# A change to a kernel

A Trainium2 kernel in raw Bass. Each change is traced through the code before it is run; then its result is given, and at the end why.

## The inputs

From the reference program:

~~~python
D_MODEL = 1024
BATCH = 1
SEQ = 256
DEPTH = 2
CHUNK = 64
N_META = 16
Q_BLOCK = 128
PAD = Q_BLOCK - N_META
N_A_LAYERS = DEPTH // 2
N_B_LAYERS = DEPTH - N_A_LAYERS
RMS_EPS = 1e-6
GN_EPS = 1e-5
ROPE_THETA = 10000.0
MASK_VALUE = -1e30
RET_HEADS = 4
RET_QK_DIM = D_MODEL // RET_HEADS
RET_V_DIM = 2 * D_MODEL // RET_HEADS
RET_IN = 2 * RET_HEADS * RET_QK_DIM + 2 * RET_HEADS * RET_V_DIM
MLA_HEADS = 8
MLA_NOPE = 128
MLA_ROPE = 64
MLA_V = 128
MLA_Q_RANK = 768
MLA_KV_RANK = 512
FFN_HIDDEN = ((8 * D_MODEL + 3 * 256 - 1) // (3 * 256)) * 256
DEPTH_2 = 1
H_A = 8
HD_A = 64
W_A = H_A * HD_A
MOBA_BLOCK = 256
MOBA_TOPK = 3
Q_CHUNK = 64
NUM_BUCKETS = 32
MAX_EXACT = NUM_BUCKETS // 2
MAX_DISTANCE = 128
H_B = 4
HD_B = 128
W_B = H_B * HD_B
CONV_K = 4
DN_CHUNK = 64
N_GROUPS = 4
EXPERTS_PER_GROUP = 8
TOPK_IN_GROUP = 2
D_FF_EXPERT = 256
D_IN = 3 * W_A + 4 * W_B + 2 * H_B + 2 * D_MODEL
N_MOD = 6
EPS = 1e-6
NEG = -1e30
_drawn_inputs = setup_inputs
def setup_inputs(seed=0):
    out = dict(first_inputs(seed))
    for name, value in second_inputs(seed + 1).items():
        if name != "x":
            out[name + "_2"] = value
    return out
def setup_inputs(seed=0):
    import zlib
    import numpy as np
    out = dict(_drawn_inputs(seed))
    spreads = {}
    factors = {'norm_mix_g': 3.749,
     'norm_ffn_g': 4.391,
     'ret_gn_g': 8.0,
     'mla_norm_kv_g': 8.0,
     'mla_kv_a_norm_g': 8.0,
     'mla_q_a_norm_g': 8.0,
     'rel_bias_2': 3.152,
     'final_norm_w_2': 7.78,
     'norm1_w_2': 8.0,
     'norm2_w_2': 4.781,
     'b_mod_2': 3.458,
     'onorm_w_2': 8.0,
     'b_rg_2': 8.0,
     'b_re_2': 23.304}
    for name, (base, spread) in spreads.items():
        noise = np.random.default_rng([zlib.crc32(name.encode()), seed]).standard_normal(out[name].shape)
        drawn = base * np.exp(spread * noise) if base else spread * noise
        out[name] = jnp.asarray(drawn.astype(out[name].dtype))
    for name, factor in factors.items():
        out[name] = (out[name] * factor).astype(out[name].dtype)
    return out
~~~

## The kernel

This version passes the check below. Parts that the changes do not touch are left out, as marked.

~~~python
from contextlib import ExitStack
import numpy as np
import concourse.bass as bass
from concourse import mybir
F32 = mybir.dt.float32
F32R = mybir.dt.float32r
ALU = mybir.AluOpType
ACT = mybir.ActivationFunctionType
AX = mybir.AxisListType.X
P = 128
D = 1024
DT = D // P
META, SEQ = 16, 256
# ... lines 14 to 16 left out
CHUNK = 64
RMS_EPS, GN_EPS = 1e-6, 1e-5
NEG = -1e30
RH, RDK, RDV = 4, 256, 512
MH, NOPE, ROPE = 8, 128, 64
# ... lines 22 to 28 left out
NG, EPG, EF = 4, 8, 256
NE = NG * EPG
BUCKETS = 32
CAP = 64
PAIRS = NE // 2
# ... lines 34 to 36 left out
UB = 8
UNIT = UB * P
SLOTS = 12
BANKS = 4
# ... lines 41 to 49 left out
TAB = {}
_at = 0
SC_W = T0 + SEQ + P
MLA_W = (META + P) + T0
MOBA_W = P + SEQ
for _name, _n in [("cos_r", T0), ("sin_r", T0), ("decay", RH * SC_W), ("cos_m", T0), ("sin_m", T0), ("mask", MLA_W),
                  ("ident", P), ("ones", P), ("upto", P), ("chunk", P), ("half0", P), ("half1", P),
                  ("level", 6 * P), ("bucket", 512), ("iota", 2 * 8), ("before", P), ("slot", CAP)]:
# ... lines 58 to 60 left out
UNITS = (MODS * D * D + D * (2 * RH * RDK + 2 * RH * RDV) + RH * RDV * D + D * (KVR + P) + D * QR + KVR * MH * 256
         + QR * MH * (NOPE + ROPE) + D * D + 2 * 3 * D * FF
         + D * (3 * 512 + 3 * 512 + 512 + 2 * D) + 2 * 512 * D + D * D + NE * 3 * D * EF) // (P * UNIT)
SPLITS = 4
FFN_UNITS = 3 * D * FF // (P * UNIT)
FFN_FIRST = [(MODS * D * D + D * (2 * RH * RDK + 2 * RH * RDV) + RH * RDV * D) // (P * UNIT)]
# ... lines 67 to 75 stand in the diff
    tab = np.zeros((P, NTAB), f)
    def put(name, a, rows=P):
        tab[:rows, TAB[name]:TAB[name] + a.shape[1]] = a
    def rope(dim):
        inv = f(1.0) / (f(10000.0) ** (np.arange(0, dim, 2, dtype=f) / f(dim)))
        ang = (np.arange(T0, dtype=f)[None, :] * inv[:, None].astype(f)).astype(f).astype(np.float64)
# ... lines 82 to 123 left out
def wide_units(w):
    k, f = w.shape
    b = w.reshape(k // P, P, f // 512, 512).transpose(2, 0, 1, 3).reshape(-1, UB // 4, P, 512)
    return b.transpose(0, 2, 1, 3).reshape(-1, P, UNIT)
def pair_units(a, b):
    k, f = a.shape
    both = np.stack([a.reshape(k, f // P, P), b.reshape(k, f // P, P)], axis=2)
    return narrow_units(both.reshape(k, 2 * f))
def weight_stream(i):
# ... lines 133 to 138 left out
    out = [wide_units(i["w_mod_2"][0]), narrow_units(np.concatenate(qk, axis=1)), wide_units(r[:, 2048:4096]),
           narrow_units(r[:, 4096:]), narrow_units(i["ret_w_o"][0]),
           pair_units(i["ffn_w1"][0], i["ffn_w3"][0]), narrow_units(i["ffn_w2"][0]),
           narrow_units(np.concatenate([kva, kva[:, KVR:]], axis=1)), narrow_units(i["mla_w_q_a"][0]),
           narrow_units(kvb[:, :, 0].reshape(KVR, D)), wide_units(kvb[:, :, 1].reshape(KVR, D)),
           narrow_units(qb[:, :, :NOPE].reshape(QR, D)), narrow_units(qb[:, :, NOPE:].reshape(QR, MH * ROPE)),
           narrow_units(i["mla_w_o"][0]),
           pair_units(i["ffn_w1"][1], i["ffn_w3"][1]), narrow_units(i["ffn_w2"][1]),
           narrow_units(w[:, 1536:3072]), narrow_units(w[:, :1024]), wide_units(w[:, 1024:1536]),
           narrow_units(w[:, 3072:3584]), narrow_units(w[:, 3592:])]
    out.append(narrow_units(np.concatenate([i["w_up_a_2"][0].reshape(512, DT, P), i["w_up_b_2"][0].reshape(512, DT, P)],
                                           axis=0).reshape(D, D)))
    out.append(narrow_units(i["w_out_2"][0]))
# ... lines 152 to 160 stand in the diff
    rep = lambda a: np.broadcast_to(np.asarray(a).reshape(1, -1), (P, np.asarray(a).size))
    conv = i["conv_w_2"][0].reshape(CONV, 12, P).transpose(2, 1, 0).reshape(P, 12 * CONV)
    rows = lambda w: w.reshape(DT, P, -1).transpose(1, 0, 2).reshape(P, -1)
    w36 = np.concatenate([i["w_rg_2"][0], i["w_re_2"][0]], axis=1)
    b36 = np.concatenate([i["b_rg_2"][0], i["b_re_2"][0]])
# ... lines 166 to 171 left out
    return np.concatenate(parts, axis=1)
def build(nc, weights, vectors_in, tables_in, tokens_in, rel_bias, skew, out):
    with ExitStack() as ctx:
        def sb(name, *shape):
            return ctx.enter_context(nc.sbuf_tensor(name, list(shape), F32))
        def sem(name):
            return ctx.enter_context(nc.semaphore(name))
        ring = sb("ring", P, SLOTS, UNIT)
# ... lines 180 to 190 left out
        zero_w = sb("zero_w", P, P)
        rt = sb("rt", P, 640)
# ... lines 193 to 195 left out
            arena = twins.enter_context(nc.sbuf_tensor("arena", [P, 23400], F32))
        hn_lo = ctx.enter_context(nc.sbuf_tensor("hn_low", [P, DT, T0], F32R))
        arena_r = ctx.enter_context(nc.sbuf_tensor("arena_r", [P, 23400], F32R))
        cursor = [0]
        def carve_r(*shape, at=None):
            return carve(*shape, at=at, arena=arena_r)
        def carve(*shape, at=None, arena=arena):
            if at is not None:
                cursor[0] = at
            n = int(np.prod(shape))
            a = arena[:, cursor[0]:cursor[0] + n]
            cursor[0] += n
            assert cursor[0] <= 23400, cursor[0]
            if len(shape) == 2:
                a = a.rearrange("p (a b) -> p a b", a=shape[0])
            return a
# ... lines 212 to 222 left out
        w_hi = carve_r(SPLITS, UNIT, at=23400 - 2 * SPLITS * UNIT)
        w_lo = carve_r(SPLITS, UNIT)
# ... lines 225 to 269 left out
        o_a = carve(4, SEQ, at=delta_at)
        p_a = carve(2, MOBA_W)
        pt_a = carve(1, 3 * P)
        m_up = carve(DT, SEQ)
        up_t = carve(2, SEQ)
# ... lines 275 to 289 stand in the diff
                        ("first1", 2), ("one1", 16), ("le2", 16), ("m2", 2), ("hit2", 16), ("first2", 2), ("one2", 16),
                        ("t_diff", 2), ("t_exp", 2), ("t_sum", 2), ("w1", 2), ("w2", 2), ("ce", 16), ("comb", 64), ("hit", 16),
                        ("used", 64), ("rank", 64), ("most", 1), ("over", 1)]:
            RT[name] = (cur, k)
            cur += k
        def router(name, groups=None):
            a, k = RT[name]
            v = rt[:, a:a + k]
            return v if groups is None else v.rearrange("p (a b) -> p a b", a=groups)
# ... lines 299 to 314 stand in the diff
            return tab[0:rows, TAB[name] + k:TAB[name] + k + n]
        ident, ones = C("ident"), C("ones")
        slot_loaded = [sem(f"slot_loaded{s}") for s in range(SLOTS)]
        unit_begun = sem("unit_begun")
        tile_done = sem("tile_done")
# ... lines 320 to 325 left out
        def S(name):
            if name not in made:
                made[name] = sem(name)
            return made[name]
# ... lines 330 to 365 left out
        def _(sp):
            def load(slot, unit):
                sp.dma_start(ring[:, slot, :], unit).then_inc(slot_loaded[slot], 16)
# ... lines 369 to 371 left out
            with sp.Fori(1, rounds) as r:
                for s in range(SLOTS):
                    sp.wait_ge(unit_begun, (r - 1) * SLOTS + s + 2)
                    load(s, weights[bass.ds(r * SLOTS + s, 1)].rearrange("a p n -> (a p) n"))
            for u in range(rounds * SLOTS, UNITS):
                sp.wait_ge(unit_begun, u - SLOTS + 2)
# ... lines 378 to 380 left out
            first = UNITS - PAIRS * SLOTS
            with sp.If(more > 1):
                with sp.Fori(1, more) as r:
                    with sp.Fori(0, PAIRS) as pair:
                        for s in range(SLOTS):
                            sp.wait_ge(unit_begun, (r * PAIRS + pair) * SLOTS + (first + s - SLOTS + 2))
# ... lines 387 to 393 left out
        def _(pool):
# ... lines 395 to 398 left out
            pool.dma_start(skew, bias_w.unsqueeze(1).to_broadcast([AH, P, 512])).then_inc(S("skew_written"), 16)
# ... lines 400 to 402 left out
            for a in range(AH):
                for off, lo, n in ((255, 0, P), (127, P, SEQ)):
                    pool.dma_start(bias_a[:, a, lo:lo + n],
                                   bass.AP(skew.tensor, a * flat + off, [[511, P], [1, n]])).then_inc(S("bias_loaded"), 16)
            pool.wait_ge(S("bias_loaded"), 16 * 2 * AH)
            def low(layer, n, turn=None):
                count = layer * FFN_UNITS + n + 1
                pool.wait_ge(S("w_hi_ready"), count if turn is None else turn * SLOTS + count)
                nc.gpsimd.tensor_tensor(w_lo[:, n % SPLITS, :], ring[:, (FFN_FIRST[layer] + n) % SLOTS, :],
                                        w_hi[:, n % SPLITS, :], ALU.subtract).then_inc(S("w_lo_ready"), 1)
# ... lines 413 to 420 left out
        def _(pe):
            mm = nc.tensor.matmul
            pos = [0, 0]
            def weight(turn=None, per_turn=0):
# ... lines 425 to 427 left out
                slot = unit % SLOTS
                if place == 0:
                    want = 16 * (unit // SLOTS + 1)
                    pe.wait_ge(slot_loaded[slot], want if turn is None else turn * (16 * per_turn) + want)
                return ring[:, slot, place * P:(place + 1) * P], place == 0
            def narrow(K, moving, cols, ready=None, turn=None, tiles_per_turn=0, rounds_per_turn=0):
# ... lines 434 to 440 left out
                for k in range(K):
                    if ready:
                        ready(k)
                    w, first = weight(turn=turn, per_turn=rounds_per_turn)
# ... lines 445 to 448 left out
            def wide(K, stationary, tiles, ready=None):
# ... lines 450 to 454 left out
                for k in range(K):
                    if ready:
                        ready(k)
                    unit, half = divmod(pos[0] // 4, 2)
                    pos[0] += 4
                    slot = unit % SLOTS
# ... lines 461 to 477 left out
            with pe.Fori(0, MODS * DT // SLOTS) as r:
                for b in range(MOD_GROUPS):
                    pe.wait_ge(S("mod_read"), r * MOD_GROUPS + b + 1)
                    for k in range(DT):
                        slot, part = divmod(b * DT + k, 2)
# ... lines 483 to 510 left out
            for hh in range(RH):
# ... lines 512 to 531 left out
                for d in range(4):
# ... lines 533 to 535 left out
                    dst, col, c0 = bank[t % BANKS], hh * RDV + d * P, 0
# ... lines 537 to 546 left out
            def split_tile(layer, first, K, high, low, cols, ready=None, turn=None):
# ... lines 548 to 552 left out
                for k in range(K):
# ... lines 554 to 561 left out
                    cut = slice(place * P, (place + 1) * P)
                    wh, wl = w_hi[:, n % SPLITS, cut], w_lo[:, n % SPLITS, cut]
                    begun = mm(dst[:, 0:cols], wh, high(k), start=k == 0, stop=False)
# ... lines 565 to 569 left out
            def feed_forward(layer, src, cols):
# ... lines 571 to 573 left out
                first = FFN_FIRST[layer] * UB
                assert pos[0] == first
                high, low = (lambda k: src(hn_hi, k)), (lambda k: src(hn_lo, k))
# ... lines 577 to 628 left out
            def values(tag, j, pv, v_cols, meta, rows, between):
# ... lines 630 to 651 left out
                last = mm(dst[rows, P:SEQ], v[:, o + 1, v_cols], pt[:, 0, SEQ:3 * P], start=False, stop=not meta,
                          skip_group_check=True)
                if meta:
                    pe.wait_ge(S(tag + "_ptm"), j + 1)
                    last = mm(dst[rows, 0:SEQ], v[0:META, 0, v_cols], pt_meta[0:META, 0, :], start=False, stop=True,
                              skip_group_check=True)
# ... lines 658 to 763 left out
            for c in range(4):
                R, tt = CHUNK * (c % 2), c // 2
                rows = slice(R, R + CHUNK)
# ... lines 767 to 825 left out
            for t in range(pos[1] - BANKS, pos[1]):
                wait_stored(pe, t)
            for tt in range(2):
                for k in range(DT):
                    last = nc.tensor.transpose(bank[2 * tt + k // 4][:, (k % 4) * P:(k % 4 + 1) * P],
# ... lines 831 to 837 stand in the diff
            used = router("used", 2)
            mm(bank[4][:, 0:NE], C("before"), used[:, 0, :], start=True, stop=True)
            mm(bank[4][:, NE:2 * NE], C("before"), used[:, 1, :], start=True, stop=False)
            mm(bank[4][:, NE:2 * NE], ones, used[:, 0, :], start=False, stop=True)
            for tt in range(2):
                last = mm(bank[4][:, 2 * NE:3 * NE], ones, used[:, tt, :], start=tt == 0, stop=tt == 1)
# ... lines 844 to 850 stand in the diff
                for k in range(4):
                    for tt in range(2):
                        last = mm(bank[3 * part][:, k * P:(k + 1) * P],
# ... lines 854 to 918 stand in the diff
        def _(act):
            fn = nc.scalar.activation
            act.dma_start(vec[:, :], vectors_in).then_inc(vec_loaded, 16)
            tile = [0]
            def take():
# ... lines 924 to 927 left out
            def norm(name, src, K, cols, width, ready, eps=RMS_EPS):
# ... lines 929 to 934 left out
                fn(rms[:, 0:cols], bank[7][:, 0:cols], ACT.Sqrt, bias=eps_col(eps), scale=1.0 / width).then_inc(rooted, 1)
# ... lines 936 to 938 left out
            fn(small[:, 0:DT], V("c", 0, DT), ACT.Silu).then_inc(S("c_silu"), 1)
            act.wait_ge(slot_loaded[SLOTS // 3], 16)
            act.dma_start(tab[:, :], tables_in).then_inc(tab_loaded, 16)
            act.wait_ge(slot_loaded[SLOTS - 1], 16)
# ... lines 943 to 948 left out
            for g in range(RH):
                for j, (lo, hi) in enumerate(TOK):
                    src, free = take()
                    fn(v_r[0:hi - lo, j, g * RDV:(g + 1) * RDV], src[0:hi - lo, :], ACT.Copy).then_inc(free, 1)
            def gn_root(hh):
                act.wait_ge(S("gn_var"), hh + 1)
                fn(rms[:, :], bank[7][:, 0:T0], ACT.Sqrt, bias=eps_col(GN_EPS), scale=1.0 / RDV).then_inc(S("gn_root"), 1)
# ... lines 956 to 958 left out
            for hh in range(RH):
                if hh:
                    gn_square(hh - 1)
                for t in range(4):
# ... lines 963 to 965 left out
                    fn(gate_r[:, 4 * hh + t, :], src[:, 0:T0], ACT.Silu).then_inc(free, 1)
                for d in range(4):
                    src, free = take()
                    fn(o_r[:, 4 * hh + d, :], src[:, 0:T0], ACT.Copy).then_inc(free, 1)
            gn_square(RH - 1)
            gn_root(RH - 1)
            def high(layer, n, turn=None):
                more = lambda v, per: v if turn is None else turn * per + v
                u = FFN_FIRST[layer] + n
                act.wait_ge(slot_loaded[u % SLOTS], more(16 * (u // SLOTS + 1), 16))
                if n >= SPLITS:
                    act.wait_ge(unit_begun, more(u - SPLITS + 2, SLOTS))
                fn(w_hi[:, n % SPLITS, :], ring[:, u % SLOTS, :], ACT.Copy).then_inc(S("w_hi_ready"), 1)
            def feed_forward(layer, first_tile, cols, src):
# ... lines 980 to 985 left out
                for k in range(DT):
                    act.wait_ge(normed, norm_out[name] + k + 1)
                    x = (lambda a: a[:, k, :]) if layer == 0 else (lambda a: a[:, k, XC])
                    fn(x(hn_hi), x(hn), ACT.Copy).then_inc(S("hn_hi_ready"), 1)
                turns = 2 * FT // SLOTS
                def gate(pair, turn=None):
# ... lines 992 to 994 left out
                    act.wait_ge(S("ff_split"), more(layer * FT + pair + 1, SLOTS // 2))
                    fn(ff_gate[:, pair % 2, 0:cols], bank[t % BANKS][:, 0:cols], ACT.Silu).then_inc(evacuated[t % BANKS], 1)
# ... lines 997 to 1003 left out
            def with_high(layer, first):
                at_unit = [2 * FT + SPLITS]
                def ready(k):
# ... lines 1007 to 1010 left out
                    wait_stored(act, first + k)
# ... lines 1012 to 1015 left out
            for t in range(KVT):
                src, free = take()
                fn(ckv[:, t, :], src[:, 0:T0], ACT.Copy).then_inc(free, 1)
            tile[0] = at["qa"]
            for t in range(QT):
                src, free = take()
                fn(cq[:, t, :], src[:, 0:SEQ], ACT.Copy).then_inc(free, 1)
            norm("ckv", lambda k: ckv[:, k, :], KVT, T0, KVR, lambda k: wait_stored(act, at["kva"] + k))
            norm("cq", lambda k: cq[:, k, :], QT, SEQ, QR, lambda k: wait_stored(act, at["qa"] + k))
            for t in range(MH):
                src, free = take()
                fn(k_m[:, t, :], src[:, 0:T0], ACT.Copy).then_inc(free, 1)
            for g in range(2):
                for j, (lo, hi) in enumerate(TOK):
                    src, free = take()
                    fn(v_m[0:hi - lo, j, g * 512:(g + 1) * 512], src[0:hi - lo, :], ACT.Copy).then_inc(free, 1)
            for t in range(MH):
                src, free = take()
                fn(q_m[:, t, :], src[:, 0:SEQ], ACT.Copy).then_inc(free, 1)
            def attention(tag, heads, probs, parts, stat, pt, store):
                for i in range(heads + 1):
# ... lines 1037 to 1043 left out
                    if i >= 1:
                        j = i - 1
                        act.wait_ge(S(tag + "_turned"), j + 1)
                        fn(pt[:, 0, :], bank[6][:, 0:3 * P], ACT.Copy).then_inc(S(tag + "_pt"), 1)
                        store(j)
            tile[0] = at["am"]
            def mla_store(j):
                src, free = take()
                fn(o_m[:, j, :], src[:, 0:SEQ], ACT.Copy).then_inc(free, 1)
# ... lines 1053 to 1063 left out
            shifted("n1", 0, lambda k: act.wait_ge(normed, norm_out["final"] + k + 1))
# ... lines 1065 to 1071 left out
            def conv_silu(first):
                for t in range(first, first + 4):
                    act.wait_ge(S("conv_done"), t + 1)
                    fn(cb[:, t, :], cb[:, t, :], ACT.Silu).then_inc(S("conv_silu"), 1)
            for t in range(12):
                src, free = take()
                fn(raw_b[:, t, CONV - 1:], src[:, 0:SEQ], ACT.Copy).then_inc(free, 1)
# ... lines 1079 to 1092 left out
            for t in range(8):
                src, free = take()
                fn(q_a[:, t, :], src[:, 0:SEQ], ACT.Copy).then_inc(free, 1)
# ... lines 1096 to 1100 left out
            for t in range(2):
                src, free = take()
                fn(v_a[:, t, :], src[:, :], ACT.Copy).then_inc(free, 1)
            for t in range(BH):
                src, free = take()
                fn(z_b[:, t, :], src[:, 0:SEQ], ACT.Silu).then_inc(free, 1)
            def gate():
# ... lines 1108 to 1134 left out
            for c in range(4):
                act.wait_ge(S("ob_done"), c + 1)
                fn(o_b[:, :, c * CHUNK:(c + 1) * CHUNK], bank[5][:, 0:BH * CHUNK].rearrange("p (a b) -> p a b", a=BH),
                   ACT.Copy).then_inc(S("ob_stored"), 1)
# ... lines 1139 to 1145 left out
            def moba_store(j):
                src, free = take()
                r = slice(AHD * (j % 2), AHD * (j % 2) + AHD)
                fn(o_a[r, j // 2, :], src[r, 0:SEQ], ACT.Copy).then_inc(free, 1)
            attention("moba", AH, p_a, [(0, P), (P, MOBA_W)], lambda i: stats[:, 64 + 8 * i:72 + 8 * i], pt_a, moba_store)
            shifted("n2", 3, lambda k: wait_stored(act, at["wout"] + k))
            act.wait_ge(S("group_diff"), 1)
            fn(router("g_exp"), router("g_diff"), ACT.Exp).then_inc(S("group_exp"), 1)
            act.wait_ge(S("top_diff"), 1)
            fn(router("t_exp"), router("t_diff"), ACT.Exp).then_inc(S("top_exp"), 1)
            for b in range(4):
                act.wait_ge(S("h_turned"), b // 2 + 1)
# ... lines 1158 to 1196 stand in the diff
            norm("final2", lambda k: h[:, k, XC], DT, SEQ, D, lambda k: act.wait_ge(S("moe_added"), k + 1))
        @block.vector
        def _(dve):
            tt_, ts_, stt = nc.vector.tensor_tensor, nc.vector.tensor_scalar, nc.vector.scalar_tensor_tensor
            steps = [0]
# ... lines 1202 to 1215 left out
            def norm_apply(src, dst, gain, K, cols):
                for k in range(K):
                    stt(dst(k), src(k), gain(k), cols, ALU.mult, ALU.mult).then_inc(normed, 1)
# ... lines 1219 to 1238 left out
            for part, gain in ((1, "n1"), (4, "n2")):
                a = mod[:, part * DT:(part + 1) * DT]
                stt(a, a, 1.0, V(gain, 0, DT), ALU.add, ALU.mult).then_inc(S("mod_ready"), 1)
# ... lines 1242 to 1245 left out
            for pair in range(2 * RH):
                t = at["qk"] + 2 * pair
                a, free = take(t)
                if pair:
                    dve.wait_ge(S("roped"), pair)
                tt_(rope_t[:, 0, :], a[:, 0:T0], C("cos_r", 0, T0), ALU.mult)
                tt_(rope_t[:, 1, :], a[:, 0:T0], C("sin_r", 0, T0), ALU.mult).then_inc(free, 1)
                a, free = take(t + 1)
                tt_(rope_t[:, 2, :], a[:, 0:T0], C("sin_r", 0, T0), ALU.mult)
                tt_(rope_t[:, 3, :], a[:, 0:T0], C("cos_r", 0, T0), ALU.mult).then_inc(free, 1)
                wait_stored(dve, t + 1)
                tt_(qk[:, 2 * pair, :], rope_t[:, 0, :], rope_t[:, 2, :], ALU.subtract)
                tt_(qk[:, 2 * pair + 1, :], rope_t[:, 1, :], rope_t[:, 3, :], ALU.add).then_inc(S("roped"), 1)
            def gn_centre(hh):
                dve.wait_ge(S("gn_mean"), hh + 1)
                a = o_r[:, 4 * hh:4 * hh + 4, :]
                stt(a, spread(bank[6][:, 0:T0], 4), -1.0 / RDV, a, ALU.mult, ALU.add).then_inc(S("gn_centred"), 1)
            def gn_apply(hh):
# ... lines 1264 to 1268 left out
                for d in range(4):
                    t = 4 * hh + d
                    wait_stored(dve, at["gate", hh] + d)
                    stt(o_r[:, t, :], o_r[:, t, :], V("gn", t), gate_r[:, t, :], ALU.mult,
                        ALU.mult).then_inc(S("ret_out"), 1)
            for hh in range(RH):
# ... lines 1275 to 1277 left out
                col = TAB["decay"] + hh * SC_W
# ... lines 1279 to 1291 left out
            def feed_forward(layer, cols, src, dst):
                name = f"ffn{layer}"
                norm_scale(name, cols)
                for k in range(DT + 1):
                    if k < DT:
                        stt(dst(hn, k), src(k), V(name, k), rstd[:, 0:cols], ALU.mult, ALU.mult).then_inc(normed, 1)
                    if k:
                        dve.wait_ge(S("hn_hi_ready"), layer * DT + k)
                        tt_(dst(hn_lo, k - 1), dst(hn, k - 1), dst(hn_hi, k - 1), ALU.subtract).then_inc(S("hn_split"), 1)
                first = at[name]
# ... lines 1302 to 1370 left out
            scale = (NOPE + ROPE) ** -0.5
# ... lines 1372 to 1429 left out
            def half(a, j):
# ... lines 1431 to 1489 left out
            for c in range(4):
                R, tt = CHUNK * (c % 2), c // 2
                rows = slice(R, R + CHUNK)
                u = u_tok.rearrange("p (a t) b -> p a t b", t=2)[rows, :, tt, :]
                if c == 0:
                    nc.vector.tensor_copy(vn[rows], u).then_inc(S("vn_ready"), 1)
                else:
                    dve.wait_ge(S("ws_done"), c)
                    tt_(vn[rows], u, psum(4)[rows], ALU.subtract).then_inc(S("vn_ready"), 1)
# ... lines 1499 to 1508 left out
            def ob_norm(j):
                ob = o_b.rearrange("p a b -> p (a b)")
                if j < 4:
                    if j == 0:
                        dve.wait_ge(S("ob_rooted"), 1)
                    part = obsq[:, j * SEQ:(j + 1) * SEQ]
                    nc.vector.reciprocal(part, part).then_inc(S("ob_inverted"), 1)
# ... lines 1516 to 1576 left out
            tt_(router("t_diff"), router("m2"), router("m1"), ALU.subtract).then_inc(S("top_diff"), 1)
# ... lines 1578 to 1593 left out
            for tt in range(2):
                last = tt_(router("used", 2)[:, tt, :].rearrange("p (g e) -> p g e", g=NG),
                           router("hit", 2)[:, tt, :].unsqueeze(1).to_broadcast([P, NG, EPG]),
                           router("g_one", 2)[:, tt, :].unsqueeze(2).to_broadcast([P, NG, EPG]), ALU.mult)
            last.then_inc(S("used_ready"), 1)
            dve.wait_ge(S("used_ready"), 1)
            dve.wait_ge(S("ranked"), 1)
            link(stt(router("rank"), bank[4][:, 0:2 * NE], FAR, router("used"), ALU.add, ALU.mult))
            ts_(router("rank"), router("rank"), FAR, None, ALU.subtract)
            link(red(router("most"), bank[4][:, 2 * NE:3 * NE], AX, ALU.max))
# ... lines 1604 to 1672 stand in the diff
            norm_scale("final2", SEQ)
            norm_apply(lambda k: h[:, k, XC], lambda k: hn[:, k, 0:SEQ], lambda k: V("final2", k), DT, rstd[:, 0:SEQ])
def kernel(**inputs):
    import concourse.bacc as bacc
    from concourse.bass_utils import run_bass_kernel_spmd
    i = {name: np.asarray(a) for name, a in inputs.items()}
    tokens = np.concatenate([i["meta"], i["x"][0]], axis=0)
# ... lines 1680 to 1694 left out
~~~

## The check

Each version is built for the chip and then run in the instruction-level simulator with its race detector on. The run must end, and the outputs must be finite and agree with the reference within bounds. A version can fail by a data race, a semaphore race, a deadlock, NaN or inf, wrong values, a read of memory that it has not written, or a refusal by the build. The simulator fills memory that was never written with NaN and refuses most reads of bytes that still belong to an earlier tile. The race detector takes semaphore waits and drains, with what follows from them, as order. Queue order serves between TensorE's matmuls and transposes, except in the row-tile case below; on another engine it does not order a compute instruction's write after an earlier compute instruction's read, whatever the distance. It also counts as data races, when nothing orders them, two engines on one PSUM bank and 32-partition quadrant, reads included; two matmuls from different row tiles of one tiling mode into one bank and quadrant; and two Pool instructions in which different Q7 cores both read or both write the same 16 partitions, the cores being counted from each operand's start partition. A wait on an engine's compute instruction covers its earlier compute instructions. Most reads of SBUF or PSUM bytes last written under another tensor's name are refused, padding included.

## Change 1, to the kernel above

~~~diff
--- before.py
+++ after.py
@@ -67,9 +67,8 @@
 FFN_FIRST.append(FFN_FIRST[0] + FFN_UNITS + (D * (KVR + P) + D * QR + KVR * MH * 256 + QR * MH * (NOPE + ROPE)
                                              + D * D) // (P * UNIT))
 PAIR_UNITS = 2 * 3 * D * EF // (P * UNIT)
-GATE_UP_UNITS = 2 * PAIR_UNITS // 3
+GATE_UP_UNITS = DT
 EXPERTS_FIRST = UNITS - PAIRS * PAIR_UNITS
-AHEAD = SPLITS - 1
 assert PAIR_UNITS == SLOTS
 def constants():
     f = np.float32
@@ -152,9 +151,10 @@
     gate, up = i["w_e_gate_2"][0].reshape(NE, D, EF), i["w_e_up_2"][0].reshape(NE, D, EF)
     down = i["w_e_down_2"][0].reshape(NE, EF, D)
     for e in range(0, NE, 2):
-        out += [wide_units(np.concatenate([gate[e + j], up[e + j]], axis=1)) for j in range(2)]
-        both = down[e:e + 2].reshape(2, 2, P, 2, 512).transpose(3, 0, 1, 2, 4).reshape(-1, 2, P, 512)
-        out.append(both.transpose(0, 2, 1, 3).reshape(-1, P, UNIT))
+        both = np.stack([np.concatenate([gate[e + j], up[e + j]], axis=1) for j in range(2)])
+        out.append(both.reshape(2, DT, P, 512).transpose(1, 2, 0, 3).reshape(DT, P, UNIT))
+        both = down[e:e + 2].reshape(2, 2, P, 2, 512)
+        out.append(both.transpose(3, 1, 2, 0, 4).reshape(4, P, UNIT))
     return np.concatenate(out, axis=0)
 def vectors(i):
     cols = lambda a: np.asarray(a).reshape(-1, P).T
@@ -275,15 +275,14 @@
         mod_diag = hn[:, :, :].rearrange("p a b -> p (a b)")[:, 0:512].rearrange("p (a b) -> p a b", a=4)
         h_tok = carve(2, D, at=0)
         sel = carve(2, P)
-        sel_w = carve(2, P)
-        sel_t = carve(1, SEQ)
         e_gate = carve(2, P)
         e_act = carve(2, P)
-        e_out = carve(2, 512)
-        e_in_hi, e_in_lo = (carve_r(DT, 3 * CAP) for _ in range(2))
-        act_hi, act_lo = (carve_r(2, 3 * CAP) for _ in range(2))
-        zeroed = arena_r[:, cursor[0] - 2 * (DT + 2) * 3 * CAP:cursor[0]].rearrange("p (a b) -> p a b", b=P)
-        assert cursor[0] <= 23400 - 2 * SPLITS * UNIT
+        e_in = carve(DT, P)
+        act_t = carve(2, P)
+        slot_w = carve(1, 2)[:, 0, 0:1]
+        silu_pad = carve(1, 2)[:, 0, 0:1]
+        sel_t = carve_r(1, SEQ)
+        out_hi, out_lo = (carve_r(2, 512) for _ in range(2))
         RT, cur = {}, 0
         for name, k in [("logits", 2 * 36), ("gmax", 2), ("g_diff", 8), ("g_exp", 8), ("g_sum", 2), ("g_top", 2),
                         ("g_hit", 8), ("g_first", 2), ("g_one", 8), ("prod", 64), ("le", 16), ("m1", 2), ("hit1", 16),
@@ -299,16 +298,14 @@
         comb = router("comb", 2)
         def flat2(a):
             return a.rearrange("p a b -> p (a b)")
-        def two_experts(a, k, n):
-            return a[:, k:k + n, :].rearrange("p a (e c) -> p a e c", e=3)[:, :, 0::2, :]
         SM = dict(c=0, g=16, beta=24, b=40, a=48, sp=56, ea=64, G=72, R=80, H=88, eG=104, eR=112, eH=120, abs=136, bg=144)
         G_COL = [(p % 2) * BH + p // 2 for p in range(2 * BH)]
         def M(name, k=0, n=1):
             return small[:, SM[name] + k:SM[name] + k + n]
         bank = [ctx.enter_context(nc.psum_tensor(f"bank{n}", [P, 512], F32)) for n in range(8)]
-        def gathered(part):
-            return bank[3 * part][:, :].rearrange("p (a e c) -> p a e c", a=4, e=2)
-        turned_act = bank[1][:, SEQ:2 * SEQ].rearrange("p (a e c) -> p a e c", a=2, e=2)
+        SLOT_W = SEQ
+        def turned_act(k, n):
+            return bank[1][:, SEQ + k * P:SEQ + (k + n) * P]
         def V(name, k=0, n=1):
             return vec[:, VEC[name] + k:VEC[name] + k + n]
         def C(name, k=0, n=P, rows=P):
@@ -831,7 +828,7 @@
                                                hn[:, k, tt * P:(tt + 1) * P], ident)
                 last.then_inc(S("h_turned"), 1)
             def zero_bank(b):
-                mm(bank[b][:, :], zero_w[:, :], C("bucket", 0, 512), start=True, stop=False, skip_group_check=True)
+                return mm(bank[b][:, :], zero_w[:, :], C("bucket", 0, 512), start=True, stop=False, skip_group_check=True)
             for b in range(5, 8):
                 zero_bank(b)
             pe.wait_ge(S("used_ready"), 1)
@@ -844,7 +841,7 @@
             last.then_inc(S("ranked"), 1)
             pe.wait_ge(S("h_tok_stored"), 4)
             pe.wait_ge(S("rounds_ready"), 1)
-            zero_bank(4)
+            zero_bank(4).then_inc(S("scattered"), 1)
             def gather(g, part):
                 if part == 0:
                     pe.wait_ge(S("sel_ready"), g + 1)
@@ -854,65 +851,68 @@
                                   h_tok[:, tt, (4 * part + k) * P:(4 * part + k + 1) * P], sel[:, tt, :],
                                   start=tt == 0, stop=tt == 1)
                 last.then_inc(S("gathered"), 1)
+            def turn_selection(g, pair):
+                for tt in range(2):
+                    nc.tensor.transpose(bank[1][:, tt * P:(tt + 1) * P], sel[:, tt, :], ident)
+                for tt in range(2):
+                    col = pair * 2 + (RT["comb"][0] + tt * NE)
+                    last = mm(bank[1][:, SLOT_W:SLOT_W + 2], sel[:, tt, :], rt[:, bass.ds(col, 2)],
+                              start=tt == 0, stop=tt == 1)
+                last.then_inc(S("sel_turned"), 1)
             def scatter(g):
-                pe.wait_ge(S("out_stored_a"), g)
-                pe.wait_ge(S("out_stored_v"), g)
+                pe.wait_ge(S("out_split"), g * 2)
                 pe.wait_ge(S("sel_t_stored"), g)
                 for t in range(DT):
-                    last = mm(bank[4 + t // 2][:, (t % 2) * SEQ:(t % 2 + 1) * SEQ],
-                              e_out[:, t // 4, (t % 4) * P:(t % 4 + 1) * P], sel_t[:, 0, :],
-                              start=False, stop=t % 2 == 1, skip_group_check=True)
+                    cut = slice((t % 4) * P, (t % 4 + 1) * P)
+                    dst = bank[4 + t // 2][:, (t % 2) * SEQ:(t % 2 + 1) * SEQ]
+                    mm(dst, out_hi[:, t // 4, cut], sel_t[:, 0, :], start=False, stop=False, skip_group_check=True)
+                    last = mm(dst, out_lo[:, t // 4, cut], sel_t[:, 0, :], start=False, stop=t % 2 == 1,
+                              skip_group_check=True)
                 return last
-            def expert_unit(g, m, dst, high, low, start, stop):
-                pe.wait_ge(S("e_lo_ready"), g * PAIR_UNITS + (m + 1))
-                for k in range(2):
-                    wh, wl = (a[:, m % SPLITS, k * 512:(k + 1) * 512] for a in (w_hi, w_lo))
-                    begun = mm(dst, high(k), wh, start=start and k == 0, stop=False)
-                    if k == 0:
-                        begun.then_inc(unit_begun, 1)
-                    mm(dst, low(k), wh, start=False, stop=False)
-                    last = mm(dst, high(k), wl, start=False, stop=stop and k == 1)
+            def expert_unit(g, m, dst, x, start, stop):
+                u = EXPERTS_FIRST + m
+                pe.wait_ge(slot_loaded[u % SLOTS], g * 16 + 16 * (u // SLOTS + 1))
+                for e in range(2):
+                    last = mm(dst[e * CAP:(e + 1) * CAP, :], x(e), ring[:, u % SLOTS, e * 512:(e + 1) * 512],
+                              start=start, stop=stop)
+                    if e == 0:
+                        last.then_inc(unit_begun, 1)
                 return last
-            def expert_pair(g, first, final):
-                pe.wait_ge(S("in_split"), g * 2 + 2)
+            def expert_pair(g, pair, first, final):
+                turn_selection(g, pair)
+                pe.wait_ge(S("in_stored"), g * 2 + 2)
+                for m in range(GATE_UP_UNITS):
+                    last = expert_unit(g, m, bank[2], lambda e: e_in[:, m, e * CAP:(e + 1) * CAP], m == 0,
+                                       m == GATE_UP_UNITS - 1)
+                last.then_inc(S("gate_up_done"), 1)
                 if not first:
-                    pe.wait_ge(S("out_stored_a"), g)
-                for m in range(GATE_UP_UNITS):
-                    e, k0 = m // 4, m % 4 * 2
-                    last = expert_unit(g, m, bank[2][:, :], lambda k: e_in_hi[:, k0 + k, e * CAP:e * CAP + P],
-                                       lambda k: e_in_lo[:, k0 + k, e * CAP:e * CAP + P], m == 0, m == GATE_UP_UNITS - 1)
-                last.then_inc(S("gate_up_done"), 1)
+                    scatter(g).then_inc(S("scattered"), 1)
                 if not final:
                     gather(g + 1, 0)
-                if not first:
-                    scatter(g)
-                pe.wait_ge(S("sel_w_ready"), g + 1)
                 pe.wait_ge(S("e_act_ready"), g + 1)
-                for tt in range(2):
-                    nc.tensor.transpose(bank[1][:, tt * P:(tt + 1) * P], sel_w[:, tt, :], ident)
+                pe.wait_ge(S("sel_t_stored"), g + 1)
                 for k in range(2):
-                    last = nc.tensor.transpose(bank[1][:, (2 + k) * P:(3 + k) * P], e_act[:, k, :], ident)
+                    last = nc.tensor.transpose(turned_act(k, 1), e_act[:, k, :], ident)
                 last.then_inc(S("act_turned"), 1)
                 if not final:
                     gather(g + 1, 1)
-                pe.wait_ge(S("act_split"), g + 1)
+                pe.wait_ge(S("act_t_stored"), g + 1)
                 for half in range(2):
-                    if half and not final:
-                        pe.wait_ge(S("in_split"), g * 2 + 4)
-                    for e in range(2):
-                        last = expert_unit(g, GATE_UP_UNITS + 2 * half + e, bank[2 + half][:, :],
-                                           lambda k: act_hi[:, k, e * CAP:e * CAP + P],
-                                           lambda k: act_lo[:, k, e * CAP:e * CAP + P], e == 0, e == 1)
+                    if not final:
+                        pe.wait_ge(S("in_stored"), g * 2 + 3 + half)
+                    for k in range(2):
+                        last = expert_unit(g, GATE_UP_UNITS + 2 * half + k, bank[3 * half],
+                                           lambda e: act_t[:, k, e * CAP:(e + 1) * CAP], k == 0, k == 1)
                     last.then_inc(S("down_done"), 1)
             pe_rounds = pe.value_load(rounds_t[0:1, 0:1], min_val=1, max_val=SEQ // CAP)
             with pe.Fori(0, pe_rounds) as r:
                 gather(r * PAIRS, 0)
                 gather(r * PAIRS, 1)
-                expert_pair(r * PAIRS, True, False)
+                expert_pair(r * PAIRS, 0, True, False)
                 with pe.Fori(1, PAIRS - 1) as pair:
-                    expert_pair(r * PAIRS + pair, False, False)
-                expert_pair(r * PAIRS + (PAIRS - 1), False, True)
-                scatter(r * PAIRS + PAIRS).then_inc(S("moe_done"), 1)
+                    expert_pair(r * PAIRS + pair, pair, False, False)
+                expert_pair(r * PAIRS + (PAIRS - 1), PAIRS - 1, False, True)
+                scatter(r * PAIRS + PAIRS).then_inc(S("scattered"), 1)
             pe.wait_ge(S("moe_added"), DT)
             norm_sum("final2", DT, SEQ)
         @block.scalar
@@ -1158,39 +1158,28 @@
                 fn(h_tok[:, b // 2, (b % 2) * 512:(b % 2 + 1) * 512], bank[b][:, :], ACT.Copy)\
                     .then_inc(S("h_tok_stored"), 1)
             act.wait_ge(S("rounds_ready"), 1)
-            def expert_high(g, m):
-                u = EXPERTS_FIRST + m
-                act.wait_ge(slot_loaded[u % SLOTS], g * 16 + 16 * (u // SLOTS + 1))
-                act.wait_ge(unit_begun, g * PAIR_UNITS + (u - SPLITS + 2))
-                fn(w_hi[:, m % SPLITS, :], ring[:, u % SLOTS, :], ACT.Copy).then_inc(S("e_hi_ready"), 1)
-            def in_high(g, part):
-                act.wait_ge(S("gathered"), g * 2 + (part + 1))
-                fn(two_experts(e_in_hi, 4 * part, 4), gathered(part), ACT.Copy).then_inc(S("in_hi_ready"), 1)
             def expert_pair(g, final):
-                for m in range(AHEAD, GATE_UP_UNITS + AHEAD):
-                    expert_high(g, m)
+                fn(silu_pad, silu_pad, ACT.Silu)
                 act.wait_ge(S("gate_up_done"), g + 1)
                 fn(flat2(e_gate), bank[2][:, 0:EF], ACT.Silu).then_inc(S("e_gate_ready"), 1)
+                act.wait_ge(S("sel_turned"), g + 1)
+                act.wait_ge(S("slot_w_stored"), g + 1)
+                act.wait_ge(S("scattered"), g + 1)
+                fn(sel_t[:, 0, :], bank[1][:, 0:SEQ], ACT.Copy).then_inc(S("sel_t_stored"), 1)
                 if not final:
-                    in_high(g + 1, 0)
+                    act.wait_ge(S("gathered"), g * 2 + 3)
+                    fn(e_in[:, 0:4, :], bank[0][:, :].rearrange("p (a b) -> p a b", a=4), ACT.Copy)\
+                        .then_inc(S("in_stored"), 1)
                 act.wait_ge(S("act_turned"), g + 1)
-                fn(two_experts(act_hi, 0, 2), turned_act, ACT.Copy).then_inc(S("act_hi_ready"), 1)
-                if not final:
-                    in_high(g + 1, 1)
-                expert_high(g, PAIR_UNITS - 1)
-                if not final:
-                    expert_high(g + 1, 0)
-                    expert_high(g + 1, 1)
-                act.wait_ge(S("down_done"), g * 2 + 1)
-                fn(e_out[:, 0, :], bank[2][:, :], ACT.Copy).then_inc(S("out_stored_a"), 1)
-                if not final:
-                    expert_high(g + 1, 2)
+                fn(flat2(act_t), turned_act(0, 2), ACT.Copy).then_inc(S("act_t_stored"), 1)
+                for half in range(2):
+                    act.wait_ge(S("down_done"), g * 2 + (half + 1))
+                    fn(out_hi[:, half, :], bank[3 * half][:, :], ACT.Copy, scale=slot_w).then_inc(S("out_hi_ready"), 1)
             act_rounds = act.value_load(rounds_t[0:1, 0:1], min_val=1, max_val=SEQ // CAP)
             with act.Fori(0, act_rounds) as r:
-                for m in range(AHEAD):
-                    expert_high(r * PAIRS, m)
-                in_high(r * PAIRS, 0)
-                in_high(r * PAIRS, 1)
+                act.wait_ge(S("gathered"), r * (2 * PAIRS) + 1)
+                fn(e_in[:, 0:4, :], bank[0][:, :].rearrange("p (a b) -> p a b", a=4), ACT.Copy)\
+                    .then_inc(S("in_stored"), 1)
                 with act.Fori(0, PAIRS - 1) as pair:
                     expert_pair(r * PAIRS + pair, False)
                 expert_pair(r * PAIRS + (PAIRS - 1), True)
@@ -1604,69 +1593,48 @@
             link(ts_(router("over"), router("most"), float(CAP), 1.0, ALU.is_gt, ALU.add))
             for n in range(2, SEQ // CAP - 1):
                 link(stt(router("over"), router("most"), float(n * CAP), router("over"), ALU.is_gt, ALU.add))
-            nc.vector.tensor_copy(zeroed, zero_w[:, :].unsqueeze(1).to_broadcast([P, 2 * (DT + 2) * 3 * CAP // P, P]))
+            nc.vector.memset(silu_pad, 0.0)
             stt(rounds_t[:, :], router("most"), float((SEQ // CAP - 1) * CAP), router("over"), ALU.is_gt,
                 ALU.add).then_inc(S("rounds_ready"), 1)
             dve.wait_ge(S("rounds_ready"), 1)
-            def expert_low(g, m):
-                dve.wait_ge(S("e_hi_ready"), g * PAIR_UNITS + (m + 1))
-                tt_(w_lo[:, m % SPLITS, :], ring[:, (EXPERTS_FIRST + m) % SLOTS, :], w_hi[:, m % SPLITS, :],
-                    ALU.subtract).then_inc(S("e_lo_ready"), 1)
-            def in_low(g, part):
-                dve.wait_ge(S("in_hi_ready"), g * 2 + (part + 1))
-                tt_(two_experts(e_in_lo, 4 * part, 4), gathered(part), two_experts(e_in_hi, 4 * part, 4),
-                    ALU.subtract).then_inc(S("in_split"), 1)
-            def select(a, pair, weighted):
+            def select(pair):
                 for tt in range(2):
                     for j in range(2):
-                        col = pair * 2 + (tt * NE + j)
-                        rank = rt[:, bass.ds(col + RT["rank"][0], 1)]
-                        dst = a[:, tt, j * CAP:(j + 1) * CAP]
-                        if weighted:
-                            share = rt[:, bass.ds(col + RT["comb"][0], 1)]
-                            last = ts_(dst, C("slot", 0, CAP), rank, share, ALU.is_equal, ALU.mult)
-                        else:
-                            last = ts_(dst, C("slot", 0, CAP), rank, None, ALU.is_equal)
-                last.then_inc(S("sel_w_ready" if weighted else "sel_ready"), 1)
+                        rank = rt[:, bass.ds(pair * 2 + (RT["rank"][0] + tt * NE + j), 1)]
+                        last = ts_(sel[:, tt, j * CAP:(j + 1) * CAP], C("slot", 0, CAP), rank, None, ALU.is_equal)
+                last.then_inc(S("sel_ready"), 1)
+            def store_in(g):
+                dve.wait_ge(S("gathered"), g * 2 + 2)
+                nc.vector.tensor_copy(e_in[:, 4:8, :], bank[3][:, :].rearrange("p (a b) -> p a b", a=4))\
+                    .then_inc(S("in_stored"), 1)
             def expert_pair(r, pair, final):
                 g = r * PAIRS + pair
-                for m in range(AHEAD, GATE_UP_UNITS):
-                    expert_low(g, m)
+                dve.wait_ge(S("sel_turned"), g + 1)
+                for e in range(2):
+                    rows = slice(e * CAP, (e + 1) * CAP)
+                    last = nc.vector.tensor_copy(slot_w[rows], bank[1][rows, SLOT_W + e:SLOT_W + e + 1])
+                last.then_inc(S("slot_w_stored"), 1)
                 if not final:
-                    select(sel, pair + 1, False)
-                for m in range(GATE_UP_UNITS, GATE_UP_UNITS + AHEAD):
-                    expert_low(g, m)
+                    select(pair + 1)
                 dve.wait_ge(S("e_gate_ready"), g + 1)
                 tt_(flat2(e_act), flat2(e_gate), bank[2][:, EF:2 * EF], ALU.mult).then_inc(S("e_act_ready"), 1)
                 if not final:
-                    in_low(g + 1, 0)
-                select(sel_w, pair, True)
-                dve.wait_ge(S("act_hi_ready"), g + 1)
-                tt_(two_experts(act_lo, 0, 2), turned_act, two_experts(act_hi, 0, 2), ALU.subtract)\
-                    .then_inc(S("act_split"), 1)
-                nc.vector.tensor_copy(sel_t[:, 0, :], bank[1][:, 0:SEQ]).then_inc(S("sel_t_stored"), 1)
-                if not final:
-                    in_low(g + 1, 1)
-                expert_low(g, PAIR_UNITS - 1)
-                if not final:
-                    for m in range(AHEAD):
-                        expert_low(g + 1, m)
-                dve.wait_ge(S("down_done"), g * 2 + 2)
-                nc.vector.tensor_copy(e_out[:, 1, :], bank[3][:, :]).then_inc(S("out_stored_v"), 1)
+                    store_in(g + 1)
+                for half in range(2):
+                    dve.wait_ge(S("out_hi_ready"), g * 2 + (half + 1))
+                    stt(out_lo[:, half, :], bank[3 * half][:, :], slot_w, out_hi[:, half, :], ALU.mult, ALU.subtract)\
+                        .then_inc(S("out_split"), 1)
             dve_rounds = dve.value_load(rounds_t[0:1, 0:1], min_val=1, max_val=SEQ // CAP)
             with dve.Fori(0, dve_rounds) as r:
-                select(sel, 0, False)
-                for m in range(AHEAD):
-                    expert_low(r * PAIRS, m)
-                in_low(r * PAIRS, 0)
-                in_low(r * PAIRS, 1)
+                select(0)
+                store_in(r * PAIRS)
                 with dve.Fori(0, PAIRS - 1) as pair:
                     expert_pair(r, pair, False)
                 expert_pair(r, PAIRS - 1, True)
-                dve.wait_ge(S("sel_w_ready"), r * PAIRS + PAIRS)
+                dve.wait_ge(S("sel_turned"), r * PAIRS + PAIRS)
                 ts_(router("rank"), router("rank"), float(CAP), None, ALU.subtract).then_inc(S("rank_shifted"), 1)
                 dve.wait_ge(S("rank_shifted"), r + 1)
-            dve.wait_ge(S("moe_done"), dve_rounds)
+            dve.wait_ge(S("scattered"), dve_rounds * PAIRS + 1)
             for k in range(DT):
                 stt(h[:, k, XC], bank[4 + k // 2][:, (k % 2) * SEQ:(k % 2 + 1) * SEQ],
                     mod[:, 5 * DT + k:5 * DT + k + 1], h[:, k, XC], ALU.mult, ALU.add).then_inc(S("moe_added"), 1)
~~~

### Trace

1. The diff, hunk by hunk.
- Constants: `GATE_UP_UNITS = DT` (8, as 2*12//3 was); AHEAD goes.
- Weight stream: each expert unit now holds one 128-row block of both experts.
- Buffers: e_in, act_t, slot_w, silu_pad in arena; sel_t, out_hi, out_lo in arena_r. sel_w, e_out and the split inputs go.
- `turned_act` and `SLOT_W` sit at bank 1 columns 256 up.
- `zero_bank` returns its matmul; the one for bank 4 increments scattered.
- PE: turn_selection (bank 1), scatter (banks 4-7), expert_unit by 64-partition halves, down into banks 0 and 3.
- ACT: silu_pad, e_gate, sel_t, e_in low half, act_t, out_hi.
- DVE: silu_pad memset, select, slot_w, e_act, e_in high half, out_lo; the last wait uses scattered.

2. Stream layout. Gate/up becomes (DT,P,2,512), so unit m holds rows m*128.. with expert e at e*512, and `ring[:, slot, e*512:...]` matches. Down is transposed (3,1,2,0,4) to half, k, P, e, 512, so unit 8+2*half+k holds chunk k. `expert_unit(g, GATE_UP_UNITS + 2*half + k, ...)` reads the same. Twelve units remain.

3. Space and names. From 0: h_tok 2048, sel 2304, e_gate 2560, e_act 2816, e_in 3840, act_t 4096, slot_w 4098, silu_pad 4100, sel_t 4356, out_hi/out_lo 6404, far below 23400. sel_t, out_hi and out_lo are written and read only as arena_r; silu_pad is memset under arena before rounds_ready, on which ACT waits. The remaining new buffers are written before read under one name.

4. Operands. `dst[e*CAP:(e+1)*CAP, :]` starts at partition 0 or 64, legal column tiles, output 512 fp32 in one bank. Each half covers two whole quadrants, so the start flag of e=1 clears only its own. K is 128 for both, hence no distinct row tiles. Scatter pairs F32R with F32R. The stt has one PSUM tensor input, and slot_w is a [P,1] scalar. Legal on the printed lines.

5. Values. slot_w: sel^T times two comb columns gives [slot, 2]; rows e take column e. The weighted output splits into hi and lo, and sel_t is 0/1. Scatter adds onto zeroed banks with start=False. The result is the weighted sum as before.

6. Does scattered deadlock? zero_bank gives 1. At g=0 ACT needs 1 for sel_t. At g=1 ACT needs 2, given by scatter(1), which needs sel_t_stored 1 and out_split 2, both from g=0. At g=15 scatter(15) gives 16. Round end: scatter(16) gives 17, which g=16 needs. DVE's last wait is rounds*16+1. Counts agree, and no cycle appears.

7. Bank 1. PE transposes, then sel_turned. DVE copies slot_w; ACT waits `slot_w_stored` before reading sel_t from bank 1, so the two readers are separated. PE waits sel_t_stored before the activation transposes overwrite column 256. The next turn_selection follows act_t_stored. Clean.

8. Banks 0, 2 and 3. DVE reads bank 2 after e_gate_ready; PE rewrites it after e_act_ready. Gather(g+1,0) writes bank 0 after scatter(g), which waits out_split 2g, covering out_hi and out_lo of g-1. For g=0, in_stored 2 covers the readers of the gathered data. DVE reads bank 0 after out_hi_ready while ACT moves on to bank 3; distinct banks.

9. in_stored has two incrementers, ACT and DVE. At g=0 PE waits 2, needing both: sound. Then half 0 waits 3. Could DVE's increment meet it in place of ACT's? DVE needs gathered 4, ACT needs gathered 3, and nothing orders the two. However PE has already waited `act_t_stored` >= 1, and ACT issues its e_in copy before act_t, so the copy is covered. Half 1 waits 4, both. Bytes are safe; a strict reading of "different increments can meet" still leaves some chance of a semaphore complaint on value 3.

10. sel. `select(pair + 1)` follows sel_turned g+1, which covers gather(g) and the turning reads. The rank shift waits sel_turned of the last pair; PE reached that only past sel_ready for it, so DVE's rank reads are covered.

11. out_hi(g) rewrites bytes PE and DVE read for g-1. ACT waits down_done, which follows scatter(g) on PE, which waited out_split 2g. Closed by that chain. act_t, e_act, e_gate and e_in follow the same way from act_turned, e_gate_ready, gate_up_done and gathered.

12. slot_w. Written by DVE: `nc.vector.tensor_copy(slot_w[rows], ...)` after `sel_turned` g+1. Read by ACT as scale in out_hi, and by DVE in `stt(out_lo[:, half, :], ..., slot_w, out_hi...)`. Pair 0 ends on DVE with the half 1 stt, incrementing out_split to 2. Pair 1 begins with a wait on sel_turned >= 2, then the write. Is the old read ordered before the write?
- ACT's reads: DVE waited out_hi_ready 2. Covered.
- DVE's own reads: sel_turned 2 comes from turn_selection(1). Before it PE waited act_t_stored 1 and in_stored 4. DVE's share of in_stored is store_in(1), issued before the stt pair. PE waits out_split 2 only in scatter(1), after turn_selection(1) and gate_up.
- DVE itself never waits on out_split.
So the write of slot_w follows DVE's earlier reads by queue position alone, which does not count as order on this engine. The Trainium skill's VectorE page likewise warns that the DRAIN is no visibility fence between same-engine instructions, though its measurements concern read after write.

13. Does it recur? Middle trip g=7: sel_turned 9 again precedes PE's wait on out_split 16, so the same gap. Round end: the final scatter waits out_split 32 before the next round's turn_selection, so the round boundary is closed. Fifteen transitions per round stay open, on every schedule.

14. silu_pad in place on ACT: act_turned of pair g follows e_act_ready, then e_gate_ready, an ACT instruction after that pad access. Ordered.

15. Weighing. Arithmetic, counts, banks and space hold. The certain fault is DVE's unordered rewrite of slot_w behind its own scalar reads, first met at pair 1. The shared in_stored value 3 comes slightly earlier but is covered by act_t_stored, so it ranks second. The forecast is a data race on slot_w.

Verdict before the run: it fails with a data race (chance of passing: 20 in 100).

### Result

The version failed with a data race.

~~~text
RaceCondition: Single-core race (core 0)
WRITE(arena) without proper synchronization with prior op READ(arena) which is DVE instruction #753, but this WRITE is only synchronized with DVE instructions through #751.
Prior Instruction I-9159 : DVE TensorScalarPtr wait:S[out_hi_ready]>=R[DVE_tmp_9156] out=[dt.float32r@arena_r_set+5892:[[23400, 128], [1, 512]]] in=[dt.float32@bank3_set:[[512, 128], [1, 512]], dt.float32@arena_set+4096:[[23400, 128], [1, 1]], dt.float32r@arena_r_set+4868:[[23400, 128], [1, 512]]] op0=AluOpType.mult reverse0=False op1=AluOpType.subtract reverse1=False apply_transpose=False is_tensor_scalar_addr=False is_scalar_tensor_tensor=True is_tensor_tensor_scan=False negate_second_output=False  update:S[out_split]++1
Current Instruction I-9108 : DVE TensorCopy wait:S[sel_turned]>=R[DVE_tmp_9105] out=[dt.float32@arena_set+4096:[[23400, 64], [1, 1]]] in=[dt.float32@bank1_set+256:[[512, 64], [1, 1]]] 
~~~

## Trying a fix

Step 12 found it: the prior READ is DVE #753, the `out_split` stt reading `slot_w`; the WRITE is pair 1's copy, covered only through #751. DVE must wait for `out_split`. Step 9's doubt is mended too: DVE's `in_stored` increment is ordered after neither the wait for three nor ACT's increment.

~~~diff
--- before.py
+++ after.py
@@ -899,6 +899,6 @@
                 pe.wait_ge(S("act_t_stored"), g + 1)
                 for half in range(2):
-                    if not final:
-                        pe.wait_ge(S("in_stored"), g * 2 + 3 + half)
+                    if half and not final:
+                        pe.wait_ge(S("in_stored"), g * 2 + 4)
                     for k in range(2):
                         last = expert_unit(g, GATE_UP_UNITS + 2 * half + k, bank[3 * half],
@@ -1625,4 +1625,5 @@
                     stt(out_lo[:, half, :], bank[3 * half][:, :], slot_w, out_hi[:, half, :], ALU.mult, ALU.subtract)\
                         .then_inc(S("out_split"), 1)
+                dve.wait_ge(S("out_split"), g * 2 + 2)
             dve_rounds = dve.value_load(rounds_t[0:1, 0:1], min_val=1, max_val=SEQ // CAP)
             with dve.Fori(0, dve_rounds) as r:
~~~

Each pair adds two to `out_split`, so the wait for `g * 2 + 2` covers both stt reads before the next `slot_w` write and needs nothing later, hence no deadlock. On PE, `act_t_stored` already covers ACT's bank 0 read; the wait for `g * 2 + 4` counts both increments before bank 3 is overwritten. No buffer grows. What remains is a later fault, in values or in a second round, that the early stop hid. Chance of passing: 83 in 100.

The patched version passed the check.

The run confirms that the wait for `out_split` closes the `slot_w` race; the version was not run on a chip. "DVE must wait for `out_split`" is too strong: a PE wait for it ahead of `turn_selection` would also order the copy. The wait cures the fault, though after a round's last pair it repeats the final `scatter`'s order. No run tested the `in_stored` hunk alone, so neither that hunk's need nor its effect is proven.

## Why change 1 failed

The check's rule decides: on DVE, queue order does not order a write after an earlier read. Before the change there was no such rewrite, because `select` took each pair's `share` straight from the `comb` columns of `rt`.

Chip harm is unclear. The Trainium skill's VectorE page measures stale read-after-write without a semaphore, a different hazard from this write-after-read; its tensor engine page calls DVE strict FIFO.

The trace in hindsight. Step 12 decided it and holds, as does step 13: the first pair of a round is protected by the final `scatter`, and the fifteen transitions within a round are not.

Step 9's doubt over `in_stored` stays unproven. The failing run had passed pair 0's wait for 3 without a complaint about that semaphore, and the patched version no longer has that wait.

To carry over. When a compute instruction on an engine other than TensorE rewrites bytes that the same engine's earlier compute instructions read, queue order does not order the write after those reads. Follow the waits and drains ahead of the write, waits on the engine's own semaphores included, and check that they cover the last of those reads, not only an earlier instruction.
